# A change to a kernel

A Trainium2 kernel in raw Bass. Each change is traced through the code before it is run; then its result is given, and at the end why.

## The inputs

From the reference program:

~~~python
D_MODEL = 1024
BATCH = 1
SEQ = 1024
DEPTH = 1
CHUNK = 64
HEAD_DIM = 64
SB_HEADS = D_MODEL // 4 // HEAD_DIM
SB_WIDTH = SB_HEADS * HEAD_DIM
SB_BLOCK = 128
LRU_WIDTH = D_MODEL // 2
LRU_BLOCKS = 8
LRU_BLOCK_DIM = LRU_WIDTH // LRU_BLOCKS
LRU_C = 8.0
CONV_WIDTH = 4
SWA_HEADS = D_MODEL // 4 // HEAD_DIM
SWA_KV_HEADS = 2
SWA_GROUP = SWA_HEADS // SWA_KV_HEADS
SWA_WIDTH = SWA_HEADS * HEAD_DIM
SWA_KV_WIDTH = SWA_KV_HEADS * HEAD_DIM
WINDOW = 128
WINDOW_CHUNKS = WINDOW // CHUNK
REL_BUCKETS = 32
REL_MAX_DIST = 128
D_MIX = SB_WIDTH + LRU_WIDTH + SWA_WIDTH
D_IN = 3 * SB_WIDTH + 2 * LRU_WIDTH + SWA_WIDTH + 2 * SWA_KV_WIDTH
D_FF = 4 * D_MODEL
EPS = 1e-6
NEG_INF = -1e30
kernel_name = "hymba_style_sb_rglru_swa_encoder"
_drawn_inputs = setup_inputs
def setup_inputs(seed: int = 0) -> dict:
    key = jax.random.key(seed)
    ks = jax.random.split(key, 20)
    f32 = jnp.float32
    L = DEPTH
    def nrm(k, shape, scale):
        return jax.random.normal(k, shape, f32) * scale
    def gain(k, shape):
        return 1.0 + 0.05 * jax.random.normal(k, shape, f32)
    a0 = jax.random.uniform(ks[10], (L, LRU_WIDTH), f32, 0.9, 0.999)
    return {
        "x": jax.random.normal(ks[0], (BATCH, SEQ, D_MODEL), f32),
        "g_pre_mix": gain(ks[1], (L, D_MODEL)),
        "w_in": nrm(ks[2], (L, D_MODEL, D_IN), D_MODEL ** -0.5),
        "conv_w": nrm(ks[3], (L, CONV_WIDTH, LRU_WIDTH), CONV_WIDTH ** -0.5),
        "conv_b": nrm(ks[4], (L, LRU_WIDTH), 0.01),
        "lru_wa": nrm(ks[5], (L, LRU_BLOCKS, LRU_BLOCK_DIM, LRU_BLOCK_DIM), LRU_BLOCK_DIM ** -0.5),
        "lru_ba": nrm(ks[6], (L, LRU_WIDTH), 0.01),
        "lru_wx": nrm(ks[7], (L, LRU_BLOCKS, LRU_BLOCK_DIM, LRU_BLOCK_DIM), LRU_BLOCK_DIM ** -0.5),
        "lru_bx": nrm(ks[8], (L, LRU_WIDTH), 0.01),
        "lru_lambda": jnp.log(a0) - jnp.log1p(-a0),
        "swa_sinks": nrm(ks[9], (L, SWA_HEADS), 0.5),
        "rel_bias": nrm(ks[11], (REL_BUCKETS, SWA_HEADS), 0.5),
        "g_group": gain(ks[12], (L, D_MIX)),
        "w_out": nrm(ks[13], (L, D_MIX, D_MODEL), D_MIX ** -0.5),
        "g_post_mix": gain(ks[14], (L, D_MODEL)),
        "g_pre_mlp": gain(ks[15], (L, D_MODEL)),
        "w_ff_in": nrm(ks[16], (L, D_MODEL, D_FF), D_MODEL ** -0.5),
        "w_ff_out": nrm(ks[17], (L, D_FF, D_MODEL), D_FF ** -0.5),
        "g_post_mlp": gain(ks[18], (L, D_MODEL)),
    }
def setup_inputs(seed=0):
    import zlib
    import numpy as np
    out = dict(_drawn_inputs(seed))
    spreads = {}
    factors = {'lru_ba': 41.591, 'lru_bx': 29.392, 'swa_sinks': 200.0}
    for name, (base, spread) in spreads.items():
        noise = np.random.default_rng([zlib.crc32(name.encode()), seed]).standard_normal(out[name].shape)
        drawn = base * np.exp(spread * noise) if base else spread * noise
        out[name] = __import__('jax').numpy.asarray(drawn.astype(out[name].dtype))
    for name, factor in factors.items():
        out[name] = (out[name] * factor).astype(out[name].dtype)
    return out
~~~

## The kernel

This version passes the check below. Parts that the changes do not touch are left out, as marked.

~~~python
import math
from contextlib import ExitStack
import numpy as np
import concourse.bass as bass
from concourse import mybir
F32 = mybir.dt.float32
F32R = mybir.dt.float32r
U32 = mybir.dt.uint32
ALU = mybir.AluOpType
ACT = mybir.ActivationFunctionType
AX_X = mybir.AxisListType.X
P = 128
BANK = 512
S = 1024
D = 1024
HEAD = 64
CHUNK = 64
DFF = 4 * D
LRU_TILES = 4
# ... lines 20 to 24 left out
SCALE = 1.0 / math.sqrt(HEAD)
GELU_C = 2.0 * math.sqrt(2.0 / math.pi)
TOK = S // P
KD = D // P
HALVES = S // BANK
GRANULE = 256
IN_COLS = [768, 1024, 1280, 1536, 0, 256, 512, 1792, 2048]
N_IN = len(IN_COLS)
OUT_K = 4
N_OUT = 4
FF_STEP = 512
N_STEPS = DFF // FF_STEP
G0 = N_IN + N_OUT
# ... lines 38 to 47 left out
def encoder_layer(nc, x, g_pre_mix, w_in, conv_w, conv_b, lru_wa, lru_ba, lru_wx, lru_bx,
# ... lines 49 to 52 left out
    with ExitStack() as ctx:
        K = 1024
        base = (nc.sbuf_base + 31) // 32 * 32
        ACT_AT, W_AT, STAGE_AT, Y_AT, X_AT, WORK_AT, CONST_AT = (
# ... lines 57 to 59 left out
        def at(name, shape, offset, dt=F32):
            return nc.alloc_sbuf_tensor_at(name, shape, dt, offset=offset)
# ... lines 62 to 65 left out
        def sem(name):
            return ctx.enter_context(nc.semaphore(name))
        act_hi = at("act_hi", [P, KD, S], ACT_AT, F32R)
        act_lo = at("act_lo", [P, KD, S], ACT_AT + 32 * K, F32R)
        vtok = at("vtok", [P, TOK, 256], ACT_AT)
        cvtok = at("cvtok", [P, TOK, P], ACT_AT + 8 * K)
        cvshift = at("cvshift", [P, TOK, P], ACT_AT + 12 * K)
# ... lines 73 to 82 stand in the diff
        junk_tail = at("junk_tail", [P, D], ACT_AT + 32 * K)
        w_hi = at("w_hi", [P, 2, 2048], W_AT, F32R)
# ... lines 85 to 87 left out
        xr = at("xr", [P, 10, S], X_AT)
        f_hi = at("f_hi", [P, OUT_K, S], X_AT, F32R)
        f_lo = at("f_lo", [P, OUT_K, S], X_AT + 16 * K, F32R)
        relu = at("relu", [P, 2, S], X_AT + 32 * K)
        work = at("work", [P, 6, S], WORK_AT)
        f_sq = at("f_sq", [P, 2, S], WORK_AT)
        ident = const("ident", P)
# ... lines 95 to 97 left out
        g_pre_mix_c = const("g_pre_mix_c", KD)
        g_pre_mlp_c = const("g_pre_mlp_c", KD)
        g_group_c = const("g_group_c", KD)
# ... lines 101 to 116 left out
        rstd = const("rstd", 3 * TOK)
# ... lines 118 to 123 left out
        rel_row = work[0:4, 1, 0:REL_SPAN + 1]
        flip = work[0:CHUNK, 3, 0:P]
# ... lines 126 to 132 stand in the diff
        gate_w_zero, gate_w_loaded = sem("gate_w_zero"), sem("gate_w_loaded")
        rel_summed, rel_copied, rel_stored, rel_back = (
            sem("rel_summed"), sem("rel_copied"), sem("rel_stored"), sem("rel_back"))
        band_ready, band_copied = sem("band_ready"), sem("band_copied")
# ... lines 137 to 143 left out
        proj_ready, proj_copied = sem("proj_ready"), sem("proj_copied")
# ... lines 145 to 149 left out
        v_turned, v_copied, cv_shifted = sem("v_turned"), sem("v_copied"), sem("cv_shifted")
        win_scores, win_max, win_exp, win_probs = (
            sem("win_scores"), sem("win_max"), sem("win_exp"), sem("win_probs"))
        win_turned, win_pt, win_out, win_copied = (
# ... lines 154 to 161 stand in the diff
            sem("mix_hi"), sem("mix_lo"))
        y_ready, y_added = sem("y_ready"), sem("y_added")
        xb_loaded = [sem(f"xb_loaded{i}") for i in range(2)]
# ... lines 165 to 181 left out
        sv_t = [y[:, 4, :], y[:, 5, :]]
        cq_t = [y[:, 6, :], y[:, 7, :]]
        ck_t, cv_t = xr[:, 8, :], xr[:, 9, :]
        o_t = [work[:, 0, :], work[:, 1, :], *[xr[:, 4 + c, :] for c in range(LRU_TILES)],
               work[:, 2, :], work[:, 3, :]]
        def w_slot(t, slot, kind):
            v = t[:, slot, :]
            return (v.rearrange("p (k n) -> p k n", k=KD) if kind == "in"
# ... lines 190 to 195 stand in the diff
            return 4 * g + 3 + n
        def slot_free(eng, g, q=None, m=None):
# ... lines 198 to 208 left out
        SB = [(p, half, j, max(0, P * j - BANK * half))
              for p in range(2) for half in range(HALVES)
              for j in reversed(range(4 * (half + 1)))]
        def first_of_chain(s):
            return s == 0 or SB[s][:2] != SB[s - 1][:2]
        def last_of_chain(s):
            return s == len(SB) - 1 or SB[s][:2] != SB[s + 1][:2]
        def chain_of(s):
            return 2 * SB[s][0] + SB[s][1]
        def diagonal(s):
            return SB[s][2] * P >= SB[s][1] * BANK
        def masked(eng, s, raw, on_diagonal):
            if diagonal(s):
# ... lines 222 to 229 stand in the diff
                if not (isinstance(piece, int) and piece < 2):
                    sp.wait_ge(w_lo_ready, piece - 1)
                sp.dma_start(dst, src).then_inc(stage_loaded[slot], 16)
# ... lines 233 to 237 left out
            def load_out(g, w, rows, col):
                for s in range(2):
                    half_granule(stage[:, s, :].rearrange("p (k n) -> p k n", k=2),
                                 w[bass.ds(rows[s], 2 * P), col:col + BANK]
                                 .rearrange("(k p) n -> p k n", p=P), 2 * g + s, s)
# ... lines 243 to 247 left out
            for g in range(2, N_IN):
                load_in(g, w_in[0], IN_COLS[g])
                if g == 2:
                    sp.wait_ge(rel_copied, 1)
                    sp.dma_start(rel_dram, rel_row).then_inc(rel_stored, 16)
                    sp.wait_ge(rel_stored, 16)
                    sliding = bass.AP(rel_dram.tensor, 0, [[1, CHUNK], [REL_SPAN + 1, 4], [1, P]])
                    sp.dma_start(rel_slide, sliding).then_inc(rel_back, 16)
# ... lines 256 to 270 stand in the diff
            load_in(G0 + 1, w_ff_in[0], GRANULE)
            for i in range(TOK):
                sp.wait_ge(h_ready, i + 1)
                sp.dma_start(h_dram[P * i:P * (i + 1), :], y[:, i, :]).then_inc(h_stored, 16)
# ... lines 275 to 287 left out
            sp.wait_ge(hid_ready, 8 * N_STEPS)
            sp.dma_start(h_back[:, :, :], h_dram.rearrange("(i p) d -> p i d", p=P))\
                .then_inc(h_loaded, 16)
            for i in range(TOK):
# ... lines 292 to 298 stand in the diff
            def after(ins):
                n[0] += 1
                ins.then_inc(pool_step, 1)
                pool.wait_ge(pool_step, n[0])
# ... lines 303 to 315 left out
            for c in range(LRU_TILES):
                g = xr[:, 4 + c, :]
                poly = work[:, 4, :]
                pool.wait_ge(proj_copied, tile_copied(2 + c // 2, c % 2))
                if c:
                    pool.wait_ge(gelu_used, c)
# ... lines 322 to 330 stand in the diff
                return nc.gpsimd.affine_select(out=t, in_=t, compare_op=ALU.is_gt, fill=0.0,
                                               base=0, pattern=[[0, 2], [1, P]],
                                               channel_multiplier=-1)
            def weights_mask(s):
                if diagonal(s):
                    b, c0 = s % 2, SB[s][3]
# ... lines 337 to 357 stand in the diff
                pool.wait_ge(y_scaled, i + 1)
# ... lines 359 to 367 left out
        def _(pe):
# ... lines 369 to 416 left out
            def token_major(slot, a_hi, a_lo, s, ks, bank, first=0, last=OUT_K - 1):
                whi, wlo = w_slot(w_hi, slot, "out"), w_slot(w_lo, slot, "out")
                for k in ks:
                    toks = slice(P * s, P * (s + 1))
                    mm = three_passes(ps[:, bank, :],
                                      (a_hi[:, k, toks], a_lo[:, k, toks]),
                                      (whi[:, k, :], wlo[:, k, :]), k == first, k == last)
                return mm
# ... lines 425 to 455 left out
            def group_sums(grp, bank, squares):
                tiles = GROUPS[grp]
                pe.wait_ge(grp_sq, sum(len(x) for x in GROUPS[:grp + 1]))
                for n in range(len(tiles)):
                    for i in range(TOK):
                        mm = nc.tensor.matmul(ps[:, bank, i:i + 1],
                                              squares[n][:, P * i:P * (i + 1)], ones[:, :],
# ... lines 463 to 487 stand in the diff
                    i, e = divmod(c, 2)
                    lo = max(0, CHUNK * (c - 1))
                    off = P - min(P, CHUNK * (c + 1) - lo)
                    mm = nc.tensor.matmul(
                        ps[CHUNK * e:CHUNK * (e + 1), b + i // 4,
                           P * (i % 4) + off:P * (i % 4 + 1)],
                        qt[rows, CHUNK * c:CHUNK * (c + 1)], ck_t[rows, lo:CHUNK * (c + 1)],
                        start=True, stop=True)
# ... lines 496 to 501 stand in the diff
                    mm = nc.tensor.transpose(ps[:, 4 + i // 4, P * (i % 4):P * (i % 4 + 1)],
                                             swa_p[:, h % 2, i, :], ident[:, :])
                mm.then_inc(win_turned, 1)
            def window_out(h):
# ... lines 506 to 511 left out
                for c in range(2 * TOK):
                    i, e = divmod(c, 2)
                    v = cvtok if e else cvshift
                    mm = nc.tensor.matmul(
                        ps[HEAD * (h % 2):HEAD * (h % 2 + 1), 6 + i // 4,
                           P * (i % 4) + CHUNK * e:P * (i % 4) + CHUNK * (e + 1)],
                        v[:, i, HEAD * kv:HEAD * (kv + 1)],
# ... lines 519 to 528 stand in the diff
                if s < 2:
# ... lines 530 to 532 left out
                for a in range(2):
                    rows = slice(HEAD * a, HEAD * (a + 1))
                    mm = nc.tensor.matmul(ps[:, 2 * (s % 2) + a, c0:],
                                          sk_t[p][rows, P * j:P * (j + 1)],
                                          sq_t[p][rows, BANK * half + c0:BANK * (half + 1)],
# ... lines 538 to 606 stand in the diff
                    if first and a == 0:
# ... lines 608 to 638 left out
        def _(act):
            n_step = [0]
            def after(ins):
                n_step[0] += 1
                ins.then_inc(act_step, 1)
                act.wait_ge(act_step, n_step[0])
            def split_hi(g, slot, q=None, m=None):
                slot_free(act, g, q, m)
                for s in range(2):
                    act.wait_ge(stage_loaded[s], 16 * (g + 1))
                    nc.scalar.copy(w_hi[:, slot, 1024 * s:1024 * (s + 1)], stage[:, s, :])\
                        .then_inc(w_hi_ready, 1)
# ... lines 651 to 672 left out
            def group_rsqrt(grp):
                cols = slice(TOK * grp, TOK * (grp + 1))
                act.wait_ge(grp_var, grp + 1)
                after(nc.scalar.activation(ln_var[:, cols], var[:, cols], ACT.Ln))
                nc.scalar.activation(rs0[:, cols], ln_var[:, cols], ACT.Exp, scale=-0.5)\
                    .then_inc(grp_rs0, 1)
            def round_inputs(first, half, gain):
                for k in range(KD):
                    t = first + KD * half + k
                    act.wait_ge(xt_ready, t + 1)
# ... lines 683 to 693 stand in the diff
                                 (lam_c, lru_lambda)):
                    act.dma_start(dst[:, :], src[0].rearrange("(c p) -> p c", p=P))\
                        .then_inc(consts_loaded, 16)
# ... lines 697 to 702 left out
            for m, w in enumerate((lru_wa, lru_wx)):
                for blk in range(2 * LRU_TILES):
                    r = HEAD * (blk % 2)
# ... lines 706 to 712 stand in the diff
            for i in range(4):
# ... lines 714 to 762 left out
            act.wait_ge(v_turned, 1)
            nc.scalar.preload_act_table_set("natural_log_exp_and_others")
            for b in range(4):
# ... lines 766 to 773 stand in the diff
                nc.scalar.activation(swa_p[:, b], swa_p[:, b], ACT.Exp).then_inc(win_exp, 1)
# ... lines 775 to 782 stand in the diff
                nc.scalar.copy(swa_pt[:, h % 2].rearrange("p i k -> p (i k)"),
                               ps[:, 4:6, :].rearrange("p b n -> p (b n)")).then_inc(win_pt, 1)
                if h % 2:
# ... lines 786 to 798 stand in the diff
                                     ps[:, 2 * (s % 2):2 * (s % 2) + 2, c0:], ACT.Exp)\
                    .then_inc(w_raw, 1)
# ... lines 801 to 808 stand in the diff
                act.wait_ge(z_abs, s + 1)
                after(nc.scalar.activation(e, e, ACT.Exp))
                nc.scalar.activation(e, e, ACT.Ln, bias=1.0).then_inc(sp_ln, 1)
                if s:
# ... lines 813 to 834 stand in the diff
            for j in range(4):
                act.wait_ge(y_added, banks_out(3) + 4 * (j + 1))
# ... lines 837 to 874 left out
        def _(dve):
            n_step = [0]
            def after(ins):
                n_step[0] += 1
                ins.then_inc(dve_step, 1)
                dve.wait_ge(dve_step, n_step[0])
            def split_lo(g, slot):
                for s in range(2):
                    dve.wait_ge(w_hi_ready, 2 * g + s + 1)
                    cols = slice(1024 * s, 1024 * (s + 1))
                    nc.vector.tensor_tensor(w_lo[:, slot, cols], stage[:, s, :],
                                            w_hi[:, slot, cols].bitcast(F32), ALU.subtract)\
                        .then_inc(w_lo_ready, 1)
# ... lines 888 to 899 left out
            def group_variance(grp, bank):
                cols = slice(TOK * grp, TOK * (grp + 1))
                dve.wait_ge(grp_sum, grp + 1)
                nc.vector.tensor_scalar(var[:, cols], ps[:, bank, 0:TOK],
                                        1.0 / (P * len(GROUPS[grp])), EPS, ALU.mult, ALU.add)\
                    .then_inc(grp_var, 1)
            def group_rsqrt(grp):
                dve.wait_ge(grp_rs0, grp + 1)
                after(newton(slice(TOK * grp, TOK * (grp + 1))))
            def rest_inputs(first, half, gain):
                for k in range(KD):
                    t = first + KD * half + k
                    dve.wait_ge(u_hi_ready, t + 1)
                    toks = slice(BANK * half, BANK * (half + 1))
                    nc.vector.scalar_tensor_tensor(
# ... lines 915 to 926 stand in the diff
            after(nc.vector.tensor_scalar(neg_decay_c[:, :], decay_c[:, :], -LRU_C, None, ALU.mult))
            nc.vector.tensor_scalar(decay_c[:, :], decay_c[:, :], LRU_C, None,
                                    ALU.mult).then_inc(lam_done, 1)
# ... lines 930 to 932 left out
            def convolution(c):
# ... lines 934 to 943 left out
                for lag in range(1, CONV_WIDTH):
                    after(ins)
                    ins = nc.vector.scalar_tensor_tensor(
# ... lines 947 to 969 left out
            def copy_scaled(g, half, n):
# ... lines 971 to 980 left out
                for dst, rows in parts:
                    ins = nc.vector.scalar_tensor_tensor(out=dst, in0=src[rows, :], scalar=scale,
# ... lines 983 to 985 left out
            for g in range(N_IN):
# ... lines 987 to 994 left out
                if 2 <= g < 2 + LRU_TILES:
# ... lines 996 to 1008 stand in the diff
                m = m_row[:, TOK * b:TOK * (b + 1)]
# ... lines 1010 to 1028 left out
            def window_norm(h):
# ... lines 1030 to 1033 left out
                after(nc.vector.tensor_reduce(d, s, AX_X, ALU.add))
                after(nc.vector.tensor_tensor(d, d, sink_e[:, TOK * b:TOK * (b + 1)], ALU.add))
# ... lines 1036 to 1081 stand in the diff
                                               in1=row_g, op0=ALU.mult, op1=ALU.mult)\
                    .then_inc(inc, 1)
            def norm_pair(j, ready, inc):
# ... lines 1085 to 1117 stand in the diff
            rest_inputs(2 * KD, 1, g_pre_mlp_c)
            dve.wait_ge(rs_row_ready, 2)
# ... lines 1120 to 1186 left out
~~~

## The check

Each version is built for the chip and then run in the instruction-level simulator with its race detector on. The run must end, and the outputs must be finite and agree with the reference within bounds. A version can fail by a data race, a semaphore race, a deadlock, NaN or inf, wrong values, a read of memory that it has not written, or a refusal by the build. The simulator fills memory that was never written with NaN and refuses most reads of bytes that still belong to an earlier tile.

## Change 1, to the kernel above

~~~diff
--- before.py
+++ after.py
@@ -73,10 +73,14 @@
         sb_e = at("sb_e", [P, 2, 2, BANK], ACT_AT + 16 * K)
         sb_l = at("sb_l", [P, 2, 2, BANK], ACT_AT + 24 * K)
         sb_w = at("sb_w", [P, 2, 2, BANK], ACT_AT + 32 * K)
-        neg_tri = at("neg_tri", [P, P], ACT_AT + 60 * K)
-        neg_ones = at("neg_ones", [P, P], ACT_AT + 61 * K)
+        neg_raw = at("neg_raw", [P, 2, P], ACT_AT + 8 * K)
+        neg_tri = at("neg_tri", [P, P], ACT_AT + 9 * K, F32R)
+        neg_ones = at("neg_ones", [P, P], ACT_AT + 9 * K + 512, F32R)
         x_again = at("x_again", [P, 4, D], ACT_AT + 16 * K)
-        sb_later = at("sb_later", [P, 2, BANK], ACT_AT + 40 * K)
+        sb_carry = at("sb_carry", [P, 2, BANK], ACT_AT + 12 * K)
+        sb_hi = at("sb_hi", [P, 2, 2, BANK], ACT_AT + 40 * K, F32R)
+        sb_lo = at("sb_lo", [P, 2, 2, BANK], ACT_AT + 24 * K, F32R)
+        y_early = at("y_early", [P, 4, D], ACT_AT + 48 * K)
         swa_p = at("swa_p", [P, 2, TOK, P], ACT_AT + 44 * K)
         swa_pt = at("swa_pt", [P, 2, TOK, P], ACT_AT + 52 * K)
         h_back = at("h_back", [P, TOK, D], ACT_AT)
@@ -126,7 +130,7 @@
         rel_slide = work[0:CHUNK, 2, 0:4 * P].rearrange("p (h k) -> p h k", h=4)
         ps = ctx.enter_context(nc.psum_tensor("ps", [P, 8, BANK], F32))
         x_loaded = [sem(f"x_loaded{i}") for i in range(2)]
-        consts_loaded = sem("consts_loaded")
+        gain_loaded, consts_loaded = sem("gain_loaded"), sem("consts_loaded")
         stage_loaded = [sem(f"stage_loaded{i}") for i in range(2)]
         w_hi_ready, w_lo_ready = sem("w_hi_ready"), sem("w_lo_ready")
         tables_ready, flip_ready = sem("tables_ready"), sem("flip_ready")
@@ -154,8 +158,11 @@
             sem("win_turned"), sem("win_pt"), sem("win_out"), sem("win_copied"))
         z_ready, z_abs, sp_ln, log_raw, log_masked = (
             sem("z_ready"), sem("z_abs"), sem("sp_ln"), sem("log_raw"), sem("log_masked"))
-        expo_ready, later_ready, w_raw, w_masked, pv_done, o_copied = (
-            sem("expo_ready"), sem("later_ready"), sem("w_raw"), sem("w_masked"),
+        log_hi, log_lo, carry_ready, carry_copied, carry_added, neg_ready = (
+            sem("log_hi"), sem("log_lo"), sem("carry_ready"), sem("carry_copied"),
+            sem("carry_added"), sem("neg_ready"))
+        expo_ready, w_raw, w_masked, pv_done, o_copied = (
+            sem("expo_ready"), sem("w_raw"), sem("w_masked"),
             sem("pv_done"), sem("o_copied"))
         grp_sq, grp_sum, grp_var, grp_rs0, mix_hi, mix_lo = (
             sem("grp_sq"), sem("grp_sum"), sem("grp_var"), sem("grp_rs0"),
@@ -190,6 +197,11 @@
                     else v.rearrange("p (k n) -> p k n", k=OUT_K))
         GROUPS = ((2, 3, 4, 5), (6, 7), (0, 1))
         Y0 = 6 * TOK
+        N_EARLY = 9
+        def bank_out(n):
+            return 5 if n < N_EARLY else 4 + n % 4
+        def early(s):
+            return max(0, N_EARLY * (s - 2) // (len(SB) - 2))
         def banks_out(n):
             return TOK * (n if n <= 2 else 2 * n - 2)
         def tile_copied(g, n):
@@ -222,8 +234,11 @@
                 eng.wait_ge(on_diagonal, sum(diagonal(r) for r in range(s + 1)))
             else:
                 eng.wait_ge(raw, s + 1)
-        def summed(s):
+        def carries(s):
             return sum(not last_of_chain(r) for r in range(s + 1))
+        def adds(s):
+            return sum(not first_of_chain(r) for r in range(s + 1))
+        SPLIT_STEP = next((s for s in range(len(SB)) if early(s) >= TOK), len(SB))
         @block.sync
         def _(sp):
             def half_granule(dst, src, piece, slot):
@@ -256,15 +271,16 @@
             for n in range(2):
                 load_out(N_IN + n, w_out[0], (2 * P, 4 * P), 512 * n)
             load_out(N_IN + 2, w_out[0], (6 * P, 0), 0)
-            sp.wait_ge(y_ready, 1)
+            load_out(N_IN + 3, w_out[0], (6 * P, 0), 512)
+            sp.wait_ge(expo_ready, len(SB))
             for i in range(4):
                 sp.dma_start(x_again[:, i, :], x[0, P * i:P * (i + 1), :])\
                     .then_inc(xb_loaded[0], 16)
             sp.wait_ge(mix_lo, KD)
+            sp.wait_ge(grp_sq, KD)
             for i in range(4):
                 sp.dma_start(work[:, i, :], x[0, P * (i + 4):P * (i + 5), :])\
                     .then_inc(xb_loaded[1], 16)
-            load_out(N_IN + 3, w_out[0], (6 * P, 0), 512)
             sp.wait_ge(grp_var, 3)
             sp.dma_start(work[:, 4, :], g_post_mix.partition_broadcast(P)).then_inc(rows_loaded, 16)
             load_in(G0, w_ff_in[0], 0)
@@ -292,7 +308,7 @@
                 sp.wait_ge(out_ready, i + 1)
                 sp.dma_start(out[0, P * i:P * (i + 1), :], y[:, i, :]).then_inc(out_stored, 16)
             sp.wait_ge(out_stored, 16 * TOK)
-        N_CONST_LOADS = 11
+        N_CONST_LOADS = 10
         @block.gpsimd
         def _(pool):
             n = [0]
@@ -322,9 +338,9 @@
                 after(nc.gpsimd.tensor_tensor(poly, g, g, ALU.mult))
                 after(nc.gpsimd.tensor_scalar(poly, poly, 0.044715, 1.0, ALU.mult, ALU.add))
                 nc.gpsimd.tensor_tensor(poly, poly, g, ALU.mult).then_inc(gelu_poly, 1)
-            pool.wait_ge(v_turned, 2)
-            after(nc.gpsimd.memset(neg_ones[:, :], -1.0))
-            nc.gpsimd.affine_select(out=neg_tri[:, :], in_=neg_ones[:, :], compare_op=ALU.is_ge,
+            pool.wait_ge(win_out, 4)
+            after(nc.gpsimd.memset(neg_raw[:, 1, :], -1.0))
+            nc.gpsimd.affine_select(out=neg_raw[:, 0, :], in_=neg_raw[:, 1, :], compare_op=ALU.is_ge,
                                     fill=0.0, base=0, pattern=[[-1, P]],
                                     channel_multiplier=1).then_inc(tables_ready, 1)
             def keep_before(t):
@@ -337,21 +353,11 @@
                     pool.wait_ge(w_raw, s + 1)
                     keep_before(sb_w[:, b, :, c0:c0 + P]).then_inc(w_masked, 1)
             for s, (p, half, j, c0) in enumerate(SB):
-                b = s % 2
-                if first_of_chain(s):
-                    if s:
-                        pool.wait_ge(expo_ready, s)
-                    after(nc.gpsimd.memset(sb_later[:, :, :], 0.0))
                 if diagonal(s):
                     pool.wait_ge(log_raw, s + 1)
-                    keep_before(sb_l[:, b, :, c0:c0 + P]).then_inc(log_masked, 1)
+                    keep_before(sb_l[:, s % 2, :, c0:c0 + P]).then_inc(log_masked, 1)
                 if s:
                     weights_mask(s - 1)
-                if not last_of_chain(s):
-                    masked(pool, s, log_raw, log_masked)
-                    pool.wait_ge(expo_ready, s + 1)
-                    nc.gpsimd.tensor_tensor(sb_later[:, :, c0:], sb_later[:, :, c0:],
-                                            sb_l[:, b, :, c0:], ALU.add).then_inc(later_ready, 1)
             weights_mask(len(SB) - 1)
             for i in range(TOK):
                 pool.wait_ge(xb_loaded[i // 4], 64)
@@ -463,25 +469,25 @@
                                               start=n == 0 and i == 0, stop=n == len(tiles) - 1,
                                               skip_group_check=True)
                 mm.then_inc(grp_sum, 1)
-            pe.wait_ge(proj_copied, 4 * N_IN)
-            group_sums(0, 2, [xr[:, c, :] for c in range(4)])
-            for i in range(TOK):
-                for a in range(2):
-                    mm = nc.tensor.transpose(ps[:, 4 + i // 2, 256 * (i % 2) + P * a:
-                                                256 * (i % 2) + P * (a + 1)],
-                                             sv_t[a][:, P * i:P * (i + 1)], ident[:, :])
-            mm.then_inc(v_turned, 1)
-            for i in range(TOK):
-                mm = nc.tensor.transpose(ps[:, i // 4, P * (i % 4):P * (i % 4 + 1)],
-                                         cv_t[:, P * i:P * (i + 1)], ident[:, :])
-            mm.then_inc(v_turned, 1)
+            def turn_v():
+                for i in range(TOK):
+                    for a in range(2):
+                        mm = nc.tensor.transpose(ps[:, 4 + i // 2, 256 * (i % 2) + P * a:
+                                                    256 * (i % 2) + P * (a + 1)],
+                                                 sv_t[a][:, P * i:P * (i + 1)], ident[:, :])
+                mm.then_inc(v_turned, 1)
+                for i in range(TOK):
+                    mm = nc.tensor.transpose(ps[:, 2 + i // 4, P * (i % 4):P * (i % 4 + 1)],
+                                             cv_t[:, P * i:P * (i + 1)], ident[:, :])
+                mm.then_inc(v_turned, 1)
             def window_scores(h):
                 kv, qt = h // 2, cq_t[h % 2]
                 rows = slice(HEAD * kv, HEAD * (kv + 1))
                 b = 2 * (h % 2)
-                pe.wait_ge(v_copied, 6)
+                if h == 0:
+                    pe.wait_ge(proj_copied, 4 * N_IN)
                 if h == 1:
-                    pe.wait_ge(grp_var, 1)
+                    pe.wait_ge(v_copied, 6)
                 if h >= 2:
                     pe.wait_ge(win_max, h - 1)
                 for c in range(2 * TOK):
@@ -496,6 +502,8 @@
                 mm.then_inc(win_scores, 1)
             def window_turn(h):
                 pe.wait_ge(win_probs, h + 1)
+                if h == 0:
+                    pe.wait_ge(grp_var, 1)
                 if h >= 1:
                     pe.wait_ge(win_pt, h)
                 for i in range(TOK):
@@ -519,10 +527,13 @@
                         swa_pt[:, h % 2, i, CHUNK * e:CHUNK * (e + 1)], start=True, stop=True)
                 mm.then_inc(win_out, 1)
             window_scores(0)
+            turn_v()
+            window_scores(1)
+            group_sums(0, 4, [xr[:, c, :] for c in range(4)])
             for h in range(4):
-                if h < 3:
-                    window_scores(h + 1)
                 window_turn(h)
+                if h < 2:
+                    window_scores(h + 2)
                 window_out(h)
             def scores(s):
                 p, half, j, c0 = SB[s]
@@ -538,69 +549,90 @@
                                           start=True, stop=False, skip_group_check=True)
                 mm.then_inc(z_ready, 1)
             def exponents(s):
-                p, half, j, c0 = SB[s]
-                masked(pe, s, log_raw, log_masked)
-                if not first_of_chain(s):
-                    pe.wait_ge(later_ready, summed(s - 1))
+                c0 = SB[s][3]
+                pe.wait_ge(log_lo, s + 1)
                 for a in range(2):
-                    bank = ps[:, 2 * (s % 2) + a, :]
-                    first = first_of_chain(s)
-                    mm = nc.tensor.matmul(bank[:, c0:], neg_tri[:, :], sb_l[:, s % 2, a, c0:],
-                                          start=False, stop=first, skip_group_check=True)
-                    if not first:
-                        c1 = SB[s - 1][3]
-                        mm = nc.tensor.matmul(bank[:, c1:], neg_ones[:, :], sb_later[:, a, c1:],
-                                              start=False, stop=True, skip_group_check=True)
+                    for part in (sb_hi, sb_lo):
+                        mm = nc.tensor.matmul(ps[:, 2 * (s % 2) + a, c0:], neg_tri[:, :],
+                                              part[:, s % 2, a, c0:], start=False,
+                                              stop=part is sb_lo, skip_group_check=True)
                 mm.then_inc(expo_ready, 1)
+            def carry(s):
+                c0 = SB[s][3]
+                if adds(s):
+                    pe.wait_ge(carry_copied, adds(s))
+                elif s == 0:
+                    pe.wait_ge(win_copied, 2)
+                for a in range(2):
+                    for part in (sb_hi, sb_lo):
+                        mm = nc.tensor.matmul(ps[:, 6 + a, c0:], neg_ones[:, :],
+                                              part[:, s % 2, a, c0:],
+                                              start=first_of_chain(s) and part is sb_hi,
+                                              stop=part is sb_lo, skip_group_check=True)
+                mm.then_inc(carry_ready, 1)
             def weighted(s):
                 p, half, j, c0 = SB[s]
                 masked(pe, s, w_raw, w_masked)
                 if first_of_chain(s):
-                    if chain_of(s) >= 2:
-                        pe.wait_ge(o_copied, chain_of(s) - 1)
+                    if chain_of(s):
+                        pe.wait_ge(o_copied, chain_of(s))
                     else:
                         pe.wait_ge(win_pt, 4)
                 for a in range(2):
                     mm = nc.tensor.matmul(
-                        ps[HEAD * a:HEAD * (a + 1), 4 + chain_of(s) % 2, c0:],
+                        ps[HEAD * a:HEAD * (a + 1), 4, c0:],
                         vtok[:, j, P * p + HEAD * a:P * p + HEAD * (a + 1)],
                         sb_w[:, s % 2, a, c0:], start=first_of_chain(s),
                         stop=last_of_chain(s), skip_group_check=True)
                 mm.then_inc(pv_done, 1)
+            def recurrent_out(n):
+                g, s = divmod(n, TOK)
+                if s == 0:
+                    pe.wait_ge(w_lo_ready, 2 * (N_IN + g + 1))
+                if n == 0:
+                    pe.wait_ge(mix_lo, 4)
+                    pe.wait_ge(grp_var, 2)
+                elif n < N_EARLY:
+                    pe.wait_ge(y_added, n)
+                elif n < N_EARLY + 4:
+                    if n == N_EARLY:
+                        pe.wait_ge(y_added, N_EARLY)
+                        pe.wait_ge(carry_copied, adds(len(SB) - 1))
+                    if bank_out(n) == 4:
+                        pe.wait_ge(o_copied, 4)
+                else:
+                    pe.wait_ge(y_added, n - 3)
+                token_major((N_IN + g) % 2, f_hi, f_lo, s, range(OUT_K), bank_out(n))\
+                    .then_inc(y_ready, 1)
             scores(0)
-            pe.wait_ge(tables_ready, 2)
+            pe.wait_ge(neg_ready, 2)
             for s in range(len(SB)):
                 if s + 1 < len(SB):
                     scores(s + 1)
+                if s and not last_of_chain(s - 1):
+                    carry(s - 1)
                 exponents(s)
                 if s:
                     weighted(s - 1)
                 if s == 1:
-                    pe.wait_ge(win_copied, 2)
-                    group_sums(1, 6, [work[:, 4, :], work[:, 5, :]])
+                    group_sums(1, 5, [work[:, 4, :], work[:, 5, :]])
+                for n in range(early(s), early(s + 1)):
+                    recurrent_out(n)
             weighted(len(SB) - 1)
-            for g in range(N_OUT):
+            for n in range(N_EARLY, 2 * TOK):
+                recurrent_out(n)
+            group_sums(2, 0, [work[:, 4, :], work[:, 5, :]])
+            for g in range(2, N_OUT):
                 slot = (N_IN + g) % 2
                 pe.wait_ge(w_lo_ready, 2 * (N_IN + g + 1))
-                pe.wait_ge(mix_lo, 4 * (g // 2 + 1))
+                pe.wait_ge(mix_lo, KD)
                 for s in range(TOK):
-                    n = banks_out(g) + (s if g < 2 else 2 * s)
-                    if n == 0:
-                        pe.wait_ge(grp_var, 2)
-                        pe.wait_ge(o_copied, 4)
-                    elif n >= 4:
-                        pe.wait_ge(y_added, n - 3)
-                    if g < 2:
-                        token_major(slot, f_hi, f_lo, s, range(OUT_K), 4 + n % 4)\
+                    n = banks_out(g) + 2 * s
+                    for part in range(2):
+                        pe.wait_ge(y_added, n + part - 3)
+                        token_major(slot, act_hi, act_lo, s, (2 * part, 2 * part + 1),
+                                    bank_out(n + part), first=2 * part, last=2 * part + 1)\
                             .then_inc(y_ready, 1)
-                        continue
-                    token_major(slot, act_hi, act_lo, s, (0, 1), 4 + n % 4, last=1)\
-                        .then_inc(y_ready, 1)
-                    pe.wait_ge(y_added, n - 2)
-                    token_major(slot, act_hi, act_lo, s, (2, 3), 4 + (n + 1) % 4, first=2)\
-                        .then_inc(y_ready, 1)
-                if g == 0:
-                    group_sums(2, 0, [work[:, 4, :], work[:, 5, :]])
             def mlp_step(q, first):
                 for a in range(2):
                     g = G0 + 4 * q + a
@@ -683,11 +715,13 @@
                     nc.scalar.activation(act_hi[:, k, BANK * half:BANK * (half + 1)],
                                          ps[:, 4 + t % 4, :], ACT.Copy, scale=gain[:, k:k + 1])\
                         .then_inc(u_hi_ready, 1)
+            with nc.allow_non_contiguous_dma(reason="one element a partition"):
+                act.dma_start(g_pre_mix_c[:, :], g_pre_mix[0].rearrange("(k p) -> p k", p=P))\
+                    .then_inc(gain_loaded, 16)
             act.dma_start(onehot_c, onehot).then_inc(consts_loaded, 16)
             act.dma_start(rel_c[0:REL_BUCKETS, :], rel_bias).then_inc(consts_loaded, 16)
             with nc.allow_non_contiguous_dma(reason="small vectors of one element a partition"):
-                for dst, src in ((g_pre_mix_c, g_pre_mix), (g_pre_mlp_c, g_pre_mlp),
-                                 (g_group_c, g_group)):
+                for dst, src in ((g_pre_mlp_c, g_pre_mlp), (g_group_c, g_group)):
                     act.dma_start(dst[:, :], src[0].rearrange("(k p) -> p k", p=P))\
                         .then_inc(consts_loaded, 16)
                 for dst, src in ((conv_b_c, conv_b), (ba_c, lru_ba), (bx_c, lru_bx),
@@ -706,7 +740,7 @@
                     act.dma_start(gate_w[r:r + HEAD, m, blk // 2, r:r + HEAD], w[0, blk])\
                         .then_inc(gate_w_loaded, 16)
             nc.scalar.preload_act_table_set("natural_log_exp_and_others")
-            act.wait_ge(consts_loaded, 16 * N_CONST_LOADS)
+            act.wait_ge(gain_loaded, 16)
             round_inputs(0, 0, g_pre_mix_c)
             split_hi(0, 0)
             act.wait_ge(eps_ready, 1)
@@ -766,8 +800,7 @@
                 nc.scalar.copy(vtok[:, 2 * b:2 * b + 2, :], ps[:, 4 + b, :]).then_inc(v_copied, 1)
             act.wait_ge(v_turned, 2)
             for b in range(2):
-                nc.scalar.copy(cvtok[:, 4 * b:4 * b + 4, :], ps[:, b, :]).then_inc(v_copied, 1)
-            group_rsqrt(0)
+                nc.scalar.copy(cvtok[:, 4 * b:4 * b + 4, :], ps[:, 2 + b, :]).then_inc(v_copied, 1)
             def window_exp(h):
                 b = h % 2
                 act.wait_ge(win_max, h + 1)
@@ -775,8 +808,10 @@
                 nc.scalar.activation(sink_e[:, TOK * b:TOK * (b + 1)],
                                      m_row[:, TOK * b:TOK * (b + 1)], ACT.Exp, scale=-1.0,
                                      bias=sink_c[:, h:h + 1]).then_inc(win_exp, 1)
+            window_exp(0)
+            window_exp(1)
+            group_rsqrt(0)
             for h in range(4):
-                window_exp(h)
                 act.wait_ge(win_turned, h + 1)
                 if h >= 2:
                     act.wait_ge(win_out, h - 1)
@@ -786,13 +821,20 @@
                     act.wait_ge(win_out, h + 1)
                     nc.scalar.copy(o_t[6 + h // 2], ps[:, 6:8, :].rearrange("p b n -> p (b n)"))\
                         .then_inc(win_copied, 1)
+                if h < 2:
+                    window_exp(h + 2)
+                nc.scalar.activation(f_hi[:, h, :], o_t[2 + h], ACT.Copy,
+                                     scale=g_group_c[:, 2 + h:3 + h]).then_inc(mix_hi, 1)
             act.wait_ge(win_copied, 2)
             for n in range(2):
                 nc.scalar.activation(work[:, 4 + n, :], o_t[6 + n], ACT.Square)\
                     .then_inc(grp_sq, 1)
             def weights_exp(s):
                 c0 = SB[s][3]
-                act.wait_ge(expo_ready, s + 1)
+                if first_of_chain(s):
+                    act.wait_ge(expo_ready, s + 1)
+                else:
+                    act.wait_ge(carry_added, adds(s))
                 if s >= 2:
                     act.wait_ge(pv_done, s - 1)
                 nc.scalar.activation(sb_w[:, s % 2, :, c0:],
@@ -801,8 +843,16 @@
             def output_copy(s):
                 p, half = SB[s][:2]
                 act.wait_ge(pv_done, s + 1)
-                nc.scalar.copy(o_t[p][:, BANK * half:BANK * (half + 1)],
-                               ps[:, 4 + chain_of(s) % 2, :]).then_inc(o_copied, 1)
+                nc.scalar.copy(o_t[p][:, BANK * half:BANK * (half + 1)], ps[:, 4, :])\
+                    .then_inc(o_copied, 1)
+            def round_log(s):
+                c0 = SB[s][3]
+                masked(act, s, log_raw, log_masked)
+                nc.scalar.copy(sb_hi[:, s % 2, :, c0:], sb_l[:, s % 2, :, c0:])\
+                    .then_inc(log_hi, 1)
+            act.wait_ge(tables_ready, 2)
+            for t, dst in enumerate((neg_tri, neg_ones)):
+                nc.scalar.copy(dst[:, :], neg_raw[:, t, :]).then_inc(neg_ready, 1)
             for s in range(len(SB)):
                 c0 = SB[s][3]
                 e = sb_e[:, s % 2, :, c0:]
@@ -813,22 +863,27 @@
                     weights_exp(s - 1)
                 if s >= 2 and last_of_chain(s - 2):
                     output_copy(s - 2)
+                round_log(s)
+                if not first_of_chain(s):
+                    c1 = SB[s - 1][3]
+                    act.wait_ge(carry_ready, carries(s - 1))
+                    if adds(s) > 1:
+                        act.wait_ge(carry_added, adds(s) - 1)
+                    nc.scalar.copy(sb_carry[:, :, c1:], ps[:, 6:8, c1:]).then_inc(carry_copied, 1)
                 if s == 4:
                     group_rsqrt(1)
-                if s % 2 and s // 2 in range(1, 1 + LRU_TILES):
-                    k = s // 2 - 1
-                    nc.scalar.activation(f_hi[:, k, :], o_t[2 + k], ACT.Copy,
-                                         scale=g_group_c[:, 2 + k:3 + k]).then_inc(mix_hi, 1)
+                if s == SPLIT_STEP:
+                    split_hi(N_IN + 2, N_IN % 2)
             weights_exp(len(SB) - 1)
             output_copy(len(SB) - 1)
-            act.wait_ge(grp_var, 2)
             act.wait_ge(o_copied, 4)
-            for n in range(2):
-                nc.scalar.activation(work[:, 4 + n, :], o_t[n], ACT.Square).then_inc(grp_sq, 1)
             for n, k in enumerate((6, 7, 0, 1)):
                 nc.scalar.activation(act_hi[:, n, :], o_t[k], ACT.Copy,
                                      scale=g_group_c[:, k:k + 1]).then_inc(mix_hi, 1)
-            split_hi(N_IN + 2, N_IN % 2)
+            for n in range(2):
+                nc.scalar.activation(work[:, 4 + n, :], o_t[n], ACT.Square).then_inc(grp_sq, 1)
+            if SPLIT_STEP == len(SB):
+                split_hi(N_IN + 2, N_IN % 2)
             group_rsqrt(2)
             split_hi(N_IN + 3, (N_IN + 1) % 2)
             split_hi(G0, G0 % 2)
@@ -915,12 +970,13 @@
                         out=act_lo[:, k, toks], in0=ps[:, 4 + t % 4, :], scalar=gain[:, k:k + 1],
                         in1=act_hi[:, k, toks].bitcast(F32), op0=ALU.mult, op1=ALU.subtract)\
                         .then_inc(u_lo_ready, 1)
+            dve.wait_ge(gain_loaded, 16)
+            rest_inputs(0, 0, g_pre_mix_c)
+            split_lo(0, 0)
             dve.wait_ge(consts_loaded, 16 * N_CONST_LOADS)
             nc.vector.tensor_scalar(lam_t[:, :].bitcast(U32), lam_c[:, :].bitcast(U32), SIGN, None,
                                     ALU.bitwise_or).then_inc(lam_abs, 1)
             after(nc.vector.tensor_scalar(decay_c[:, :], lam_c[:, :], -1.0, 0.0, ALU.mult, ALU.max))
-            rest_inputs(0, 0, g_pre_mix_c)
-            split_lo(0, 0)
             rsqrt(slice(0, TOK), 1)
             dve.wait_ge(lam_ln, 1)
             after(nc.vector.tensor_tensor(decay_c[:, :], decay_c[:, :], lam_t[:, :], ALU.add))
@@ -996,13 +1052,13 @@
                     convolution(g - 2)
                 copy_scaled(g, 1, 1)
                 split_lo(g + 2, g % 2)
-            group_variance(0, 2)
-            dve.wait_ge(v_copied, 6)
-            nc.vector.memset(cvshift[0:CHUNK, 0, :], 0.0).then_inc(cv_shifted, 1)
-            nc.vector.tensor_copy(cvshift[0:CHUNK, 1:TOK, :], cvtok[CHUNK:P, 0:TOK - 1, :])\
-                .then_inc(cv_shifted, 1)
-            nc.vector.tensor_copy(cvshift[CHUNK:P, :, :], cvtok[0:CHUNK, :, :])\
-                .then_inc(cv_shifted, 1)
+            def shift_v():
+                dve.wait_ge(v_copied, 6)
+                nc.vector.memset(cvshift[0:CHUNK, 0, :], 0.0).then_inc(cv_shifted, 1)
+                nc.vector.tensor_copy(cvshift[0:CHUNK, 1:TOK, :], cvtok[CHUNK:P, 0:TOK - 1, :])\
+                    .then_inc(cv_shifted, 1)
+                nc.vector.tensor_copy(cvshift[CHUNK:P, :, :], cvtok[0:CHUNK, :, :])\
+                    .then_inc(cv_shifted, 1)
             def window_max(h):
                 b = h % 2
                 s = swa_p[:, b]
@@ -1036,46 +1092,77 @@
                 after(nc.vector.reciprocal(d, d))
                 nc.vector.tensor_tensor(s, s, d.unsqueeze(2).to_broadcast([P, TOK, P]),
                                         ALU.mult).then_inc(win_probs, 1)
+            def rest_group(n, k, hi, lo, at_k):
+                dve.wait_ge(mix_hi, n + 1)
+                nc.vector.scalar_tensor_tensor(
+                    out=lo[:, at_k, :], in0=o_t[k], scalar=g_group_c[:, k:k + 1],
+                    in1=hi[:, at_k, :].bitcast(F32), op0=ALU.mult, op1=ALU.subtract)\
+                    .then_inc(mix_lo, 1)
+            window_max(0)
+            shift_v()
+            window_max(1)
+            group_variance(0, 4)
             for h in range(4):
-                window_max(h)
                 window_norm(h)
+                if h == 0:
+                    group_rsqrt(0)
+                if h < 2:
+                    window_max(h + 2)
+                rest_group(h, h + 2, f_hi, f_lo, h)
             def minus_abs(s):
                 c0 = SB[s][3]
                 dve.wait_ge(z_ready, s + 1)
                 nc.vector.tensor_scalar(sb_e[:, s % 2, :, c0:].bitcast(U32),
                                         ps[:, 2 * (s % 2):2 * (s % 2) + 2, c0:].bitcast(U32),
                                         SIGN, None, ALU.bitwise_or).then_inc(z_abs, 1)
-            def rest_group(n, k, hi, lo, at_k):
-                dve.wait_ge(mix_hi, n + 1)
-                nc.vector.scalar_tensor_tensor(
-                    out=lo[:, at_k, :], in0=o_t[k], scalar=g_group_c[:, k:k + 1],
-                    in1=hi[:, at_k, :].bitcast(F32), op0=ALU.mult, op1=ALU.subtract)\
-                    .then_inc(mix_lo, 1)
+            def recurrent_row(n):
+                g, s = divmod(n, TOK)
+                dve.wait_ge(y_ready, n + 1)
+                dst = (y_early if s < 4 else y)[:, s, BANK * g:BANK * (g + 1)]
+                nc.vector.tensor_scalar(dst, ps[:, bank_out(n), :], rstd[:, s:s + 1], None,
+                                        ALU.mult).then_inc(y_added, 1)
             minus_abs(0)
             for s in range(len(SB)):
                 c0 = SB[s][3]
                 dve.wait_ge(sp_ln, s + 1)
                 if s >= 2:
-                    dve.wait_ge(later_ready, summed(s - 2))
+                    dve.wait_ge(carry_ready, carries(s - 2))
                     dve.wait_ge(expo_ready, s - 1)
                 nc.vector.scalar_tensor_tensor(
                     out=sb_l[:, s % 2, :, c0:], in0=ps[:, 2 * (s % 2):2 * (s % 2) + 2, c0:],
                     scalar=0.0, in1=sb_e[:, s % 2, :, c0:], op0=ALU.max, op1=ALU.add)\
                     .then_inc(log_raw, 1)
                 if s + 1 < len(SB):
-                    if s >= 1:
-                        dve.wait_ge(log_raw, s)
+                    dve.wait_ge(log_raw, s + 1)
                     minus_abs(s + 1)
+                dve.wait_ge(log_hi, s + 1)
+                nc.vector.tensor_tensor(sb_lo[:, s % 2, :, c0:], sb_l[:, s % 2, :, c0:],
+                                        sb_hi[:, s % 2, :, c0:].bitcast(F32), ALU.subtract)\
+                    .then_inc(log_lo, 1)
+                if s:
+                    for n in range(early(s - 1), early(s)):
+                        recurrent_row(n)
+                if not first_of_chain(s):
+                    c1 = SB[s - 1][3]
+                    dve.wait_ge(expo_ready, s + 1)
+                    dve.wait_ge(carry_copied, adds(s))
+                    z = ps[:, 2 * (s % 2):2 * (s % 2) + 2, c1:]
+                    nc.vector.tensor_tensor(z, z, sb_carry[:, :, c1:], ALU.add)\
+                        .then_inc(carry_added, 1)
                 if s == 1:
-                    group_rsqrt(0)
-                if s == 3:
-                    group_variance(1, 6)
+                    group_variance(1, 5)
                 if s == 5:
                     group_rsqrt(1)
-                if s % 2 and s // 2 in range(1, 1 + LRU_TILES):
-                    rest_group(s // 2 - 1, s // 2 + 1, f_hi, f_lo, s // 2 - 1)
-            for n, k in enumerate((6, 7, 0, 1)):
-                rest_group(4 + n, k, act_hi, act_lo, n)
+                if s == SPLIT_STEP:
+                    split_lo(N_IN + 2, N_IN % 2)
+            for i, n in enumerate(range(early(len(SB) - 1), 2 * TOK)):
+                recurrent_row(n)
+                if i < 4:
+                    rest_group(4 + i, (6, 7, 0, 1)[i], act_hi, act_lo, i)
+            if SPLIT_STEP == len(SB):
+                split_lo(N_IN + 2, N_IN % 2)
+            group_variance(2, 0)
+            group_rsqrt(2)
             def scaled_row(i, row_g, inc):
                 row = y[:, i, :]
                 nc.vector.scalar_tensor_tensor(out=row, in0=row, scalar=rstd[:, i:i + 1],
@@ -1085,33 +1172,27 @@
                 rsqrt(slice(2 * j, 2 * j + 2), ready)
                 for i in (2 * j, 2 * j + 1):
                     scaled_row(i, work[:, 4, :], inc)
-            for g in range(N_OUT):
+            for g in range(2, N_OUT):
                 cols = slice(BANK * (g % 2), BANK * (g % 2 + 1))
                 for s in range(TOK):
-                    for grp in ((0,) if g < 2 else (1, 2)):
-                        n = banks_out(g) + (s if g < 2 else 2 * s + grp - 1)
+                    for grp in (1, 2):
+                        n = banks_out(g) + 2 * s + grp - 1
                         dve.wait_ge(y_ready, n + 1)
-                        r = rstd[:, TOK * grp + s:TOK * grp + s + 1]
-                        if grp == 0:
-                            nc.vector.tensor_scalar(y[:, s, cols], ps[:, 4 + n % 4, :], r, None,
-                                                    ALU.mult).then_inc(y_added, 1)
-                        else:
-                            if grp == 2:
-                                dve.wait_ge(y_added, n)
-                            nc.vector.scalar_tensor_tensor(
-                                out=y[:, s, cols], in0=ps[:, 4 + n % 4, :], scalar=r,
-                                in1=y[:, s, cols], op0=ALU.mult, op1=ALU.add)\
-                                .then_inc(y_added, 1)
+                        if grp == 2 or s >= 4:
+                            dve.wait_ge(y_added, n)
+                        nc.vector.scalar_tensor_tensor(
+                            out=y[:, s, cols], in0=ps[:, bank_out(n), :],
+                            scalar=rstd[:, TOK * grp + s:TOK * grp + s + 1],
+                            in1=(y_early if grp == 1 and s < 4 else y)[:, s, cols],
+                            op0=ALU.mult, op1=ALU.add).then_inc(y_added, 1)
                     if g == 3 and s % 2 and s > 1:
                         if s == 3:
                             dve.wait_ge(rows_loaded, 16)
                         norm_pair(s // 2 - 1, s // 2 + 1, y_scaled)
                 if g < N_OUT - 1:
-                    split_lo(N_IN + g + 2, (N_IN + g) % 2)
-                if g == 0:
-                    group_variance(2, 0)
-                if g == 1:
-                    group_rsqrt(2)
+                    split_lo(N_IN + g + 1, (N_IN + g + 1) % 2)
+                else:
+                    split_lo(G0, G0 % 2)
             norm_pair(3, 5, y_scaled)
             rest_inputs(2 * KD, 0, g_pre_mlp_c)
             rsqrt(slice(0, TOK), 6)
~~~

### Trace

1. The hunks in order.
 - SBUF map: neg_raw at 8K, F32R neg_tri/neg_ones at 9K/9.5K, sb_carry 12K-16K, sb_hi 40K-48K, sb_lo 24K-32K, y_early 48K-64K (offsets from ACT_AT). sb_later goes.
 - Semaphores: gain_loaded, log_hi, log_lo, carry_ready, carry_copied, carry_added and neg_ready are new; later_ready goes.
 - Helpers: N_EARLY, bank_out, early, carries, adds, SPLIT_STEP.
 - Sync: load_out(12) moves up; x_again waits on expo_ready; work[0:4] also waits on grp_sq.
 - N_CONST_LOADS goes from 11 to 10.
 - Pool: masks only, and neg_raw instead of neg_ones.
 - PE: turn_v sits between window scores, cv turns use banks 2-3, group sums use banks 4, 5 and 0, carry uses banks 6-7, weighted uses bank 4, and recurrent_out interleaves.
 - ACT: gain wait, window order, f_hi early, round_log, carry copy, split_hi(11) in the loop.
 - DVE: constants later, window order, rest_group early, sb_lo, carry add, recurrent_row, split_lo shifted by one.

2. Loop constants. SB has 2*(4+8)=24 steps. early(s)=9*(s-2)//22 gives early(4)=0, early(5)=1, early(21)=7, early(22)=8, early(23)=8, early(24)=9. SPLIT_STEP is 22. PE emits out(0) at step 4, out(7) at step 21 and out(8) at step 23. DVE emits row 7 at step 22 and row 8 after the loop.

3. Constants. The list was 2+3+4 plus others for 11; one moved away, so 10 fits. ACT now waits only `gain_loaded`. Is another constant read too soon on ACT? lam_c work follows lam_abs, which DVE increments after `consts_loaded`. g_group_c and sink_c are read after win_max or grp_var, both from DVE after that wait. The bias reads and the PE table matmul are in left-out lines; nothing printed exposes them. DVE rest_inputs(0) needs only ACT's rounding, so moving it first makes no cycle.

4. Windows. window_scores(0) writes banks 0-1 after proj_copied 36. turn_v writes 4-7, then 2-3. window_scores(1) writes 2-3 after `v_copied, 6`, so those copies are done. group_sums(0,4) uses bank 4, whose v copy is also done; window_turn(0) reuses it after grp_var 1. DVE runs max(0), shift, max(1), variance(0), norm(0); ACT runs exp(0), exp(1), rsqrt(0). DVE group_rsqrt(0) needs grp_rs0, which needs win_max 2 and grp_var 1, both already issued. max(2) needs scores(2), queued behind turn(0), which needs win_probs 1. No cycle. Gate PSUM banks are in left-out lines; the verdict does not use them.

5. Early f_hi/f_lo. f_hi[h] overwrites xr slots 0-3, the squares PE reads in group_sums(0). ACT waited grp_var 1 in group_rsqrt(0), which follows grp_sum 1. f_lo[h] lies on xr[4+h], its own in0, at equal addresses; ACT's read finished, since DVE waits mix_hi h+1. ACT h=0 runs exp(2) before f_hi(0), while DVE runs max(2) before rest_group(0). Closed.

6. SBUF overlaps. neg_raw lies in cvtok, and Pool waits win_out 4. ACT writes neg_tri after tables_ready 2, and PE waits neg_ready 2. sb_carry lies in cvshift, free after win_out 4, which ACT waited. sb_hi slot 1 (44K-48K) lies on swa_p slot 0; ACT has waited win_turned 4. y_early covers swa_p slot 1 and swa_pt; row 0 waits y_ready 1, behind window_out(3) on PE.

7. sb_lo covers sb_l exactly. Is sb_l lost too early? Its readers are the Pool mask, ACT round_log (log_hi) and the subtraction, which waits log_hi. At step s the next sb_l write waits carry_ready carries(s-2) and expo_ready s-1, so both matmuls on that slot are finished. The same waits protect sb_hi, because round_log follows log_raw or log_masked.

8. Carry in banks 6-7. Step 0: carry(0), issued at PE step 1, waits win_copied 2 and starts the bank at c0=384. ACT step 1 waits carry_ready 1 and copies columns 384 on; DVE adds them to z from c1=384 after expo_ready 2 and carry_copied 1. carry(1) waits carry_copied 1 and writes from 256 without start. Does 256-383 hold stale bits? The Trainium skill's PSUM page says first_mm clears has_written for the whole 2 KiB bank in the written quadrants, so the hi pass overwrites there and the lo pass adds. At the new chain, s=4: adds(4)=3, so carry(4) waits the third copy before starting again. sb_carry reuse waits carry_added adds(s)-1. The sums equal the old neg_ones times sb_later.

9. PSUM ordering on z. DVE's log read precedes log_lo, which gates exponents; the add follows expo_ready; the exponential follows carry_added, or expo_ready at a chain's first step. One PSUM input and one SBUF input is legal for VectorE by the skill's PSUM page, and the output is fp32.

10. Cycle test at a middle step s. ACT weights_exp(s-1) needs carry_added from DVE step s-1, which needs exponents(s-1), which needs log_lo, which needs log_hi from ACT step s-1. carry_copied also comes from ACT step s-1. Row n at DVE step s needs out(n) from PE step s-1, whose weighted(s-2) needs ACT step s-1. out(n) needs row n-1, at least a step earlier. All dependencies point backwards.

11. Banks 4 and 5. weighted starts a chain after o_copied equals chain_of(s). At the first boundary, weighted(4) needs o_copied 1, made by ACT step 5 before round_log(5), with pv_done 4 from PE step 4; exponents(5) precedes weighted(4), which also resolves. out(0) in bank 5 waits grp_var 2, past the variance read; n=1..9 each wait y_added n. n=10, 11 use 6 and 7 after all carry copies, n=12 uses 4 after o_copied 4, and n=13 waits y_added 10 for bank 5. From 16 on the distance-four wait holds.

12. Weight slots. split_hi(11) at ACT step 22 needs out(7), at PE step 21: reached. slot_free is left out, but w_lo is written only after w_hi_ready. DVE then splits 12 after g=2 and 13 after g=3. Can 13 be too late? ACT goes straight from split_hi(13) to the y_added loop, and stage load 13 needs w_lo_ready 25/26, from split 12. Sync's load of 14 may wait; no g=3 norm depends on it. Load 12 before expo_ready 24 needs w_lo_ready 24, from DVE step 22: no cycle.

13. Tail. x_again (16K-32K) starts after expo_ready 24, past all sb_e and sb_lo reads. act_hi slots 0-3 follow o_copied 4; act_lo slots 0-3 end at 48K, below y_early. work[0:4] reloads after mix_lo 8 and grp_sq 8, covering both readers. Second squares in work[4:6] rely on the grp_var 2 wait inside ACT group_rsqrt(1) at step 4. y_early reads for n=16 follow y_ready 17, behind y_added 13, which covers rows 8-11. y rows 4-7 hold sv_t and cq_t, dead by then.

14. Forecast. No printed line yields a fault. The riskiest new access is the in-place sb_lo over sb_l with the shared carry banks; `dve.wait_ge(carry_ready, carries(s - 2))` and `pe.wait_ge(carry_copied, adds(s))` close it. Residual risk lies in the left-out waits for constants, gate banks and slot_free. A pass is expected.

Verdict before the run: it passes the check (chance of passing: 82 in 100).

### Result

The version passed the check.

## Why change 1 passed

A near version failed with a data race:

~~~text
RaceCondition: Single-core race (core 0)
WRITE(work_77) without proper synchronization with prior op READ(work_77) which is Activation instruction #267, but this WRITE is only synchronized with Activation instructions through #266. The current op is SDMA packets on HWDGE queue of SP (qSPDynamicHW) engines 0,1,2,3,4,5,6,7,8,9,10,11,12,13,14,15 (#40 on engine 0).
Prior Instruction I-4141 : ACT Activation out=[dt.float32@work_77_set+4096:[[6144, 128], [1, 1024]]] in=[dt.float32@work_77_set:[[6144, 128], [1, 1024]], 0, 1, 0] func=ActivationFunctionType.Square  update:S[grp_sq]++1
[cut]
~~~

From that version to this one:

~~~diff
--- before.py
+++ after.py
@@ -278,4 +278,5 @@
                     .then_inc(xb_loaded[0], 16)
             sp.wait_ge(mix_lo, KD)
+            sp.wait_ge(grp_sq, KD)
             for i in range(4):
                 sp.dma_start(work[:, i, :], x[0, P * (i + 4):P * (i + 5), :])\
~~~

The easiest place to break was the reload of `work[:, i, :]` for slots 0 to 3. By `o_t`, `work[:, 0, :]` and `work[:, 1, :]` hold the attention outputs.

The change reorders their last readers on ACT. The `Square` pair used to come before the four `mix_hi` copies, so `sp.wait_ge(mix_lo, KD)` also covered the squares: DVE's rest groups waited for later ACT work. Now the squares follow the copies. The eighth `mix_lo` shows only that the copies and DVE's reads are done.

The added `sp.wait_ge(grp_sq, KD)` closes this. `grp_sq` reaches 8 as 4 recurrent squares, 2 window squares and the 2 moved ones.

The near version lacks only that line. Its message names Activation #267, a `Square` from work element 0 to element 4096, that is slot 0 into slot 4, with `S[grp_sq]++1`. The DMA write was synchronized only through #266, likely the last `mix_hi` copy.

The rule comes from the message: with no drain or barrier between them, a DMA write over bytes that an engine such as ACT has read needs a wait that reaches that engine's last read. The other new sharing holds by printed waits: `sb_l` reuse by `carries(s - 2)` and `expo_ready`, banks 6 and 7 by `carry_copied`.

On a chip. No chip run of this version is shown, and a pass in the simulator leaves that open.

The trace in hindsight. Step 13 decided it: "work[0:4] reloads after mix_lo 8 and grp_sq 8, covering both readers". It did not say that moving the squares made the second wait necessary. The pass settles for the simulator the carry and `sb_lo` reuse of steps 7 to 11 and the weight-slot order of step 12. Steps 3, 4 and 12 left the unprinted table, gate-bank and `slot_free` lines open; the run met no fault there.

To carry over. When reads are reordered on one engine, recheck every DMA that overwrites their source: a counter that used to imply the last reader may now stop before it, and, with no drain or barrier between, a wait that reaches that reader is needed, such as one on its own semaphore.
